# A change to a kernel

A Trainium2 kernel in raw Bass. Each change is traced through the code before it is run; then its result is given, and at the end why.

## The inputs

From the reference program:

~~~python
D_MODEL = 1024
BATCH = 1
SEQ = 512
DEPTH = 2
DEC_BATCH = 8
DEC_SEQ = 1
PAST_LEN = 4096
PAGE_SIZE = 128
N_EVEN = (DEPTH + 1) // 2
N_ODD = DEPTH // 2
CHUNK = 64
CONV_W = 4
EPS = 1e-6
DN_HEADS = 4
DN_DK = 128
DN_DV = 128
DN_QK = DN_HEADS * DN_DK
DN_V = DN_HEADS * DN_DV
DN_CONV_DIM = 2 * DN_QK + DN_V
SSM_HEADS = 8
SSM_P = 64
SSM_INNER = SSM_HEADS * SSM_P
SSM_GROUPS = 2
SSM_N = 128
SSM_CONV_DIM = SSM_INNER + 2 * SSM_GROUPS * SSM_N
MIX_EVEN = DN_V + SSM_INNER
IN_EVEN = DN_CONV_DIM + 2 * DN_HEADS + DN_V + SSM_INNER + SSM_CONV_DIM + SSM_HEADS
GLA_HEADS = 4
GLA_DK = 128
GLA_DV = 256
GLA_K = GLA_HEADS * GLA_DK
GLA_V = GLA_HEADS * GLA_DV
GLA_LR = 16
GLA_NORMALIZER = 16.0
IN_ODD = 2 * GLA_K + 2 * GLA_V + GLA_LR
PEER_HEADS = 8
PEER_DQ = 256
PEER_NKEYS = 128
PEER_TOPK = 16
PEER_N = PEER_NKEYS * PEER_NKEYS
PEER_BLOCK = 256
kernel_name = "hybrid_gdn_ssd_gla_peer_step"
~~~

The reference program's inputs, by name, type and shape:

~~~text
x_prompt: float32 [1, 512, 1024]
x_sample: float32 [8, 1, 1024]
state_dn_conv: float32 [1, 8, 3, 1536]
state_dn: float32 [1, 8, 4, 128, 128]
state_ssm_conv: float32 [1, 8, 3, 1024]
state_ssm: float32 [1, 8, 8, 64, 128]
state_gla: float32 [1, 8, 4, 128, 256]
ln_mix: float32 [2, 1024]
ln_ffn: float32 [2, 1024]
ln_final: float32 [1024]
w_in_even: float32 [1, 1024, 3600]
w_out_even: float32 [1, 1024, 1024]
dn_conv_w: float32 [1, 4, 1536]
dn_a_log: float32 [1, 4]
dn_dt_bias: float32 [1, 4]
dn_norm_w: float32 [1, 128]
ssm_conv_w: float32 [1, 4, 1024]
ssm_conv_b: float32 [1, 1024]
ssm_a_log: float32 [1, 8]
ssm_dt_bias: float32 [1, 8]
ssm_d: float32 [1, 8]
ssm_norm_w: float32 [1, 512]
w_in_odd: float32 [1, 1024, 3088]
gla_w_gate2: float32 [1, 16, 512]
gla_b_gate: float32 [1, 512]
gla_norm_w: float32 [1, 256]
w_out_odd: float32 [1, 1024, 1024]
peer_w_q: float32 [2, 1024, 2048]
peer_keys1: float32 [2, 8, 128, 128]
peer_keys2: float32 [2, 8, 128, 128]
peer_u: float32 [2, 16384, 1024]
peer_v: float32 [2, 16384, 1024]
~~~

## The kernel

This version passes the check below. Parts that the changes do not touch are left out, as marked.

~~~python
import concourse.bass as bass
from concourse import mybir
from contextlib import ExitStack
P = 128
D = 1024
KD = D // P
NP_TOK = 512
NS_TOK = 8
T = 520
EPS = 1e-6
NKEY = 128
TOPK = 16
PH = 8
NEXP = NKEY * NKEY
NPICK = PH * TOPK
RING = 7
SMALL = 8
DIAGS = 4
WSLOTS = 3
STEPS = 138
LEVELS = 7
GC = 32
BIG = 1e30
IDENT, ONES, CAUSAL, STRICT, LEVEL0 = 0, 1, 2, 3, 4
GLAMASK = LEVEL0 + LEVELS
NMASK = GLAMASK + 1
NLOADS = 12
GEMMS = [("even_in", 28), ("even_out", 8), ("query0", 16), ("odd_in", 24), ("odd_out", 8), ("query1", 16)]
BLOCKS = dict(GEMMS)
BASE = {name: sum(b for _, b in GEMMS[:k]) for k, (name, _) in enumerate(GEMMS)}
NBLOCKS = sum(BLOCKS.values())
S = 4
PAIR_AT = (0, 256)
PAIR_N = (256, 264)
MAXN = 264
TILE_AT = (0, 128, 256, 384, 512)
ROWS = (P, P, P, P, NS_TOK)
ORDER = [(name, p) for names in (("even_in", "even_out", "query0"), ("odd_in", "odd_out", "query1"))
         for p in range(2) for name in names]
FIRST_BLOCK = {k: sum(BLOCKS[n] for n, _ in ORDER[:i]) for i, k in enumerate(ORDER)}
UNITS = [(L, t) for L in range(2) for t in (0, 1, S, 2, 3)]
COUNT = [NS_TOK if t == S else NPICK for _, t in UNITS]
FIRST = [sum(COUNT[:u]) for u in range(len(UNITS) + 1)]
SHARE = {0: "00211111", 1: "11123100", 3: "01221112", 4: "22100000", 5: "01221111", 6: "11222100"}
WHICH = ((), (2,), (1, 3), (1, 2, 3), (0, 1, 2, 3))
ASIDE = [u in SHARE and 0 < k < COUNT[u] - 1 and k % 4 in WHICH[int(SHARE[u][k // 16])]
         for u in range(len(UNITS)) for k in range(COUNT[u])]
SUMMED = [sum(ASIDE[:g]) for g in range(len(ASIDE) + 1)]
TURNED = [g - n for g, n in enumerate(SUMMED)]
HAS_ASIDE = [any(ASIDE[FIRST[u]:FIRST[u + 1]]) for u in range(len(UNITS))]
HSLOT = (0, 1, 0, 1, 2)
BEFORE = {u: [v for v in range(u) if HSLOT[UNITS[v][1]] == HSLOT[UNITS[u][1]]][-1:] for u in range(len(UNITS))}
END = 1 << 30
EVEN_B, ODD_A, ODD_B = 0, 260, 521
RATE = {"even_in": 6, "even_out": 6, "query0": 6, "odd_in": 4, "odd_out": 4, "query1": 4}
LEAD = 2
TOPK_AT = [(-1, 1, -1), (0, 4, 127), (213, 6, 255), (229, 6, 263), (264, 5, 391),
           (432, 2, 519), (521, 5, 647), (732, 6, 775), (748, 6, 783), (785, 3, 911)]
def even_slot(p, off):
    return min(EVEN_B + off, FIRST[2] - 1) if p else -1
def odd_slot(p, off):
    return min(ODD_B + off, FIRST[7] - 1) if p else min(ODD_A + off, FIRST[5] - 1)
def topk_slot(u, off):
    at, _, limit = TOPK_AT[u]
    return -1 if u == 0 else min(at + off, limit)
def step_off(u, i):
    return 5 + i // TOPK_AT[u][1]
def done_off(name, j):
    return (KD * j + KD - 1) // RATE[name]
E_NORM, E_IN, E_GATE, E_L2, E_SCAN, E_SCAN_LEN = 0, 8, 46, 52, 56, 37
E_SAMPLE, E_MIX, E_OUT, E_QUERY = 130, 166, 173, 190
O_NORM, O_IN, O_GK, O_SCAN, O_SCAN_LEN = 0, 13, 62, 70, 18
O_SAMPLE = 106
O_MIX, O_OUT, O_QUERY = (107, 148), (115, 156), (137, 178)
class Strand:
    def __init__(self, work):
        self.work = work
        self.slot = next(work, END)
    def upto(self, now):
        while self.slot <= now:
            self.slot = next(self.work, END)
def build_program(nc, io):
    f32, u32 = mybir.dt.float32, mybir.dt.uint32
    ALU = mybir.AluOpType
    ACT = mybir.ActivationFunctionType
    X = mybir.AxisListType.X
    with ExitStack() as ctx:
        def sb(name, shape, dt=f32):
            return ctx.enter_context(nc.sbuf_tensor(name, shape, dt))
        sems = {}
        def sem(name):
            if name not in sems:
                sems[name] = ctx.enter_context(nc.semaphore(name))
            return sems[name]
# ... lines 95 to 98 left out
        iota = sb("iota", [P, TOPK])
# ... lines 100 to 110 left out
        ps = ctx.enter_context(nc.psum_tensor("ps", [P, 8, 512], f32))
# ... lines 112 to 114 left out
        def mask4(k):
            return masks[:, k:k + 1, :].to_broadcast([P, 4, P])
        def bank4(bank):
            return ps[:, bank, :].rearrange("p (h i) -> p h i", h=4)
# ... lines 119 to 122 left out
        picked = sb("picked", [P, 2, NPICK], u32)
        gates = sb("gates", [P, 2, NPICK])
        ids = sb("ids", [P, 2, NPICK])
# ... lines 126 to 135 left out
        KEEP = 8912
        keep = sb("keep", [P, KEEP])
        SCRATCH = 11400
        scratch = sb("scratch", [P, SCRATCH])
        class Region:
            def __init__(self, of, size, at=0):
                self.of, self.at, self.end = of, at, size
# ... lines 143 to 218 left out
        query = tk.take(2 * PH, MAXN)
        keys = tk.take(2 * PH, NKEY)
        score = tk.take(2 * PH, NKEY)
        eq = score.rearrange("p a b -> p (a b)").rearrange("p (h c) -> p h c", h=PH)
        cand_at = tk.at
        cand = tk.take(PH, TOPK * TOPK)
        late = Region(scratch, tk.at, cand_at)
        posu = late.take(PH, TOPK, dt=u32)
        posf = late.take(PH, TOPK)
        diff = late.take(PH, TOPK)
        ssum = late.take(PH)
        topv = tk.take(2 * PH, TOPK)
        topi = tk.take(2 * PH, TOPK, dt=u32)
        topf = tk.take(2 * PH, TOPK)
        bests = tk.take(PH, TOPK)
        bestj = tk.take(PH, TOPK, dt=u32)
        zq = Region(scratch, tk.at, cand_at).take(2 * PH, P)
# ... lines 236 to 257 left out
        FINAL = ((0, 256, 7, 792), (256, 128, 9, 916), (384, 136, 10, END - 1))
        def norm_no(k, p):
            return 8 + p if k == 4 else 4 * (k // 2) + 2 * p + k % 2
        def norm_cols(k, p):
            return FINAL[p][0:2] if k == 4 else (PAIR_AT[p], PAIR_N[p])
        def norm_slot(k, p):
            if k == 4:
                return lambda off: FINAL[p][3] + off if p < 2 else END - 1
            if k < 2:
                base = E_NORM if k == 0 else E_OUT
                return lambda off: even_slot(p, base + off)
            base = O_NORM if k == 2 else O_OUT[p]
            return lambda off: odd_slot(p, base + off)
        def square_off(k, c):
            return c if k % 2 == 0 else done_off(("even_out", "odd_out")[k // 2], c) + 1
        def even_scan(n):
            return lambda off: even_slot(n // 2, E_SCAN + E_SCAN_LEN * (n % 2) + off)
        def odd_scan(n):
            return lambda off: odd_slot(n // 2, O_SCAN + O_SCAN_LEN * (n % 2) + off)
        block = ctx.enter_context(nc.Block())
        @block.sync
        def _(sp):
            n = 0
            for dst, src in ((masks[:, :, :], io["masks"]), (xT[:, :, :], io["xT"]), (ln[:, :, :], io["ln"]),
# ... lines 282 to 285 left out
                             (a_log[:, :], io["a_log"].to_broadcast([P, 12]))):
                sp.dma_start(dst, src).then_inc(sem("params"), 16)
                n += 1
            assert n == NLOADS
# ... lines 290 to 297 left out
        def _(pool):
            LAG = RING
            def even(p):
                def at(off):
                    return even_slot(p, off + LAG)
# ... lines 303 to 335 left out
                if p:
                    pool.wait_ge(sem("even_stored"), 64)
                pool.dma_start(keys, io["keys"][0]).then_inc(sem("keys_loaded"), 16)
            def odd(p):
                def at(off):
                    return odd_slot(p, off + LAG)
# ... lines 342 to 361 left out
                pool.wait_ge(sem("h_ready"), norm_no(3, p) + 1)
                pool.dma_start(keys, io["keys"][1]).then_inc(sem("keys_loaded"), 16)
            def mixers():
                for layer in (even, odd):
                    for p in range(2):
                        yield from layer(p)
                for p in range(3):
                    yield norm_slot(4, p)(20 + LAG)
                    pool.wait_ge(sem("h_ready"), norm_no(4, p) + 1)
                    c0, n = norm_cols(4, p)
                    pool.dma_start(io["o_y"][:, :, c0:c0 + n], y_out[p]).then_inc(sem("y_stored"), 16)
            pool.iota(iota[:, :], pattern=[[1, TOPK]], base=0, channel_multiplier=0,
                      allow_small_or_imprecise_dtypes=True).then_inc(sem("iota_ready"), 1)
            front = Strand(mixers())
            front.upto(-1)
            for u, (L, t) in enumerate(UNITS):
                if t == S:
                    pool.wait_ge(sem("tail_chosen"), L + 1)
                else:
                    pool.wait_ge(sem("chosen"), u + 1)
                for k in range(COUNT[u]):
                    g = FIRST[u] + k
                    index = tail_pick[:, k:k + 1] if t == S else picked[:, HSLOT[t], k:k + 1]
                    if g >= RING and ASIDE[g - RING]:
                        pool.wait_ge(sem("side_done"), SUMMED[g - RING + 1])
                    elif g >= RING:
                        pool.wait_ge(sem("v_done"), TURNED[g - RING + 1])
                    pool.indirect_dma_start(
                        out=ring[:, g % RING, :], out_offset=None, in_=io["uv"][L],
                        in_offset=bass.IndirectOffsetOnAxis(ap=index, axis=0)).then_inc(sem(f"uv_loaded{g % RING}"), 16)
                    front.upto(g)
            front.upto(END - 1)
# ... lines 394 to 399 left out
        @block.tensor
        def _(pe):
            def mm(out, lhsT, rhs, start=True, stop=True):
                return pe.matmul(out, lhsT, rhs, start=start, stop=stop)
            def norm(k, p):
                n = norm_cols(k, p)[1]
                yield norm_slot(k, p)(square_off(k, KD - 1) + 1)
                pe.wait_ge(sem("squares_added"), (norm_no(k, p) + 1) * KD)
                mm(ps[:, 2, 0:n], ones, nacc[:, 0:n]).then_inc(sem("ssq_ready"), 1)
            def gemm(name, p, slot, off, norm):
                n = PAIR_N[p]
                yield slot(p, off)
                pe.wait_ge(sem("h_ready") if norm is not None else sem("mix_ready"),
                           norm_no(norm, p) + 1 if norm is not None else 2 * (name == "odd_out") + p + 1)
                for j in range(BLOCKS[name]):
                    b = FIRST_BLOCK[name, p] + j
                    for c in range(KD):
                        if (KD * j + c) % RATE[name] == 0:
                            yield slot(p, off + (KD * j + c) // RATE[name])
                        if c == 0:
                            pe.wait_ge(sem(f"w_loaded{b % WSLOTS}"), 16 * (b // WSLOTS + 1))
                            if b >= 2:
                                pe.wait_ge(sem("gemm_free"), b - 1)
                        last = mm(ps[:, 2 + b % 2, 0:n], wring[:, b % WSLOTS, c, :], hT[:, c, 0:n], c == 0, c == KD - 1)
                    last.then_inc(sem("gemm_done"), 1)
            def scan_even(n):
                slot = even_scan(n)
                at = 128 * (n % 2)
                def col(b):
                    return conv[:, b, at:at + P]
                yield slot(0)
                pe.wait_ge(sem("g_ready"), n // 2 + 1)
                pe.wait_ge(sem("even_group"), n + 1)
                pe.wait_ge(sem("l2_done"), 2 * (n // 2) + 2)
                for h in range(12):
# ... lines 435 to 527 left out
            ROW_BANK = (2, 3, 6, 7)
            def sample_even():
                def slot(off):
                    return even_slot(1, E_SAMPLE + 4 + off)
# ... lines 532 to 618 left out
            def scan_odd(n):
# ... lines 620 to 626 left out
                last.then_inc(sem("bt_mm"), 1)
                pe.wait_ge(sem("gemm_free"), FIRST_BLOCK["odd_in", n // 2] + BLOCKS["odd_in"])
                for b in range(8):
                    if b % 4 == 0:
# ... lines 631 to 664 left out
                def slot(off):
                    return odd_slot(1, O_SAMPLE + off + 2)
# ... lines 667 to 725 left out
            def mixers():
                pe.wait_ge(sem("params"), 16 * NLOADS)
                for layer in (even, odd):
                    for p in range(2):
                        yield from layer(p)
                for p in range(3):
                    yield from norm(4, p)
            def choice():
                for u, (L, t) in enumerate(UNITS):
                    rows, p = ROWS[t], t >= 2
                    at = TILE_AT[t] - PAIR_AT[p]
                    yield topk_slot(u, 0)
                    pe.wait_ge(sem("keys_loaded"), 16 * (2 * L + p + 1))
                    name = f"query{L}"
                    pe.wait_ge(sem("gemm_free"), FIRST_BLOCK[name, int(p)] + BLOCKS[name])
                    if u:
                        pe.wait_ge(sem("htok_ready"), u)
                    if t == 3:
                        pe.wait_ge(sem("dotted"), FIRST[u - 1])
                    if t == 2:
                        pe.wait_ge(sem("tail_chosen"), L + 1)
                    if t == S:
                        pe.wait_ge(sem("padded"), L + 1)
                    for k in range(2 * PH):
                        if k % 4 == 0:
                            yield topk_slot(u, k // 4)
                        if t == S:
                            last = mm(ps[:, 4, 0:NKEY], zq[:, k, :], keys[:, k, :], k == 0, k == 2 * PH - 1)
                            continue
                        last = mm(ps[0:rows, 4 + k // 4, (k % 4) * P:(k % 4 + 1) * P], query[:, k, at:at + rows], keys[:, k, :])
                    last.then_inc(sem("score_mm"), 1)
                    yield topk_slot(u, 5)
                    pe.wait_ge(sem("score_ready"), u + 1)
                    for c in range(KD):
                        last = pe.transpose(ps[0:rows, 4 + c // 4, (c % 4) * P:(c % 4 + 1) * P], hT[:, c, at:at + rows], ident)
                    last.then_inc(sem("htok_mm"), 1)
                    if t == S:
                        yield topk_slot(u, 7)
                        pe.wait_ge(sem("halves_ready"), L + 1)
                        for side in range(2):
                            last = mm(ps[R64, 6, side * 2 * TOPK:(side + 1) * 2 * TOPK], side_sel[side], s_top)
                        last.then_inc(sem("halves_mm"), 1)
                        yield topk_slot(u, 13)
# ... lines 769 to 772 left out
            def spread(L, b):
                if b >= 2:
                    pe.wait_ge(sem("dotted"), FIRST[5 * L + 2] + b - 1)
                for h in range(2):
                    last = mm(ps[:, 4 + 2 * (b % 2) + h, :], ident[0:NS_TOK, b:b + 1].to_broadcast([NS_TOK, P]),
                              htok[0:NS_TOK, 2, 512 * h:512 * h + 512])
                last.then_inc(sem("spread"), 1)
# ... lines 780 to 817 left out
        def _(act):
            def f(out, in_, func, **k):
                return act.activation(out, in_, func, **k)
            def square(k, p, c):
                c0, n = norm_cols(k, p)
                q = norm_no(k, p)
                if k == 4:
                    act.wait_ge(sem("added"), FINAL[p][2])
                elif k % 2:
                    act.wait_ge(sem("gemm_free"), FIRST_BLOCK[("even_out", "odd_out")[k // 2], p] + c + 1)
                elif k:
                    act.wait_ge(sem("added"), (2, 5)[p])
                if q * KD + c > 1:
                    act.wait_ge(sem("squares_added"), q * KD + c - 1)
                f(nsq[:, c % 2, 0:n], xT[:, c, c0:c0 + n], ACT.Square).then_inc(sem("squares_ready"), 1)
            def root(k, p):
                n = norm_cols(k, p)[1]
                act.wait_ge(sem("ssq_ready"), norm_no(k, p) + 1)
                f(nrt[:, 0:n], ps[:, 2, 0:n], ACT.Sqrt, scale=1.0 / D, bias=eps[:, 0:1]).then_inc(sem("root_ready"), 1)
            def norm(k, p):
                slot = norm_slot(k, p)
                for c in range(KD):
                    yield slot(square_off(k, c))
                    square(k, p, c)
                yield slot(square_off(k, KD - 1) + 2)
                root(k, p)
            def copy(name, p, j, dst):
                b = FIRST_BLOCK[name, p] + j
                act.wait_ge(sem("gemm_done"), b + 1)
                f(dst, ps[:, 2 + b % 2, 0:PAIR_N[p]], ACT.Copy).then_inc(sem("gemm_free"), 1)
            def query_copies(L, p, slot, off):
                for j in range(2 * PH):
                    yield slot(p, off + done_off(f"query{L}", j) + 1)
                    if p and j == 0:
                        for name, count in ((("even_stored", 64),), (("gla_chunk_stored0", 32), ("gla_chunk_stored1", 32)))[L]:
                            act.wait_ge(sem(name), count)
                    copy(f"query{L}", p, j, query[:, j, 0:PAIR_N[p]])
            def roots(count, out, in_, scale, e):
                act.wait_ge(sem("sums_ready"), count)
                f(out, in_, ACT.Sqrt, scale=scale, bias=eps[:, e:e + 1]).then_inc(sem("roots_ready"), 1)
            def scan_even(n):
                slot = even_scan(n)
                yield slot(5)
                act.wait_ge(sem("dec_ready"), n + 1)
                f(dec, dec, ACT.Exp).then_inc(sem("dec_exp"), 1)
                f(egc, gct, ACT.Exp)
                f(erow, ps[:, 2:5, :].rearrange("p b (h i) -> p (b h) i", h=4), ACT.Exp).then_inc(sem("erow_ready"), 1)
                for l in range(1, LEVELS):
                    yield slot(12 + 3 * (l - 1))
                    act.wait_ge(sem("vt_mm"), 6 * n + l)
                    f(vt, bank4(2), ACT.Copy).then_inc(sem("vt_ready"), 1)
                yield slot(29)
                act.wait_ge(sem("wt_mm"), n + 1)
                f(wt, bank4(7), ACT.Copy, scale=-1.0).then_inc(sem("wt_ready"), 1)
                yield slot(30)
                act.wait_ge(sem("vn_mm"), n + 1)
                f(vn, bank4(2), ACT.Copy).then_inc(sem("vn_ready"), 1)
            def even(p):
                n = PAIR_N[p]
# ... lines 877 to 890 left out
                yield even_slot(p, E_IN + done_off("even_in", 27) + 2)
                act.wait_ge(sem("gemm_free"), FIRST_BLOCK["even_in", p] + 28)
                f(gz[:, :, 0:n], gz[:, :, 0:n], ACT.Silu).then_inc(sem("gz_ready"), 1)
                if p:
# ... lines 895 to 935 left out
            def scan_odd(n):
                slot = odd_scan(n)
                yield slot(1)
                act.wait_ge(sem("dm_ready"), n + 1)
                f(e_q, dm, ACT.Exp)
                f(e_k, dm, ACT.Exp, scale=-1.0)
                f(e_b, bt, ACT.Exp)
                f(dl, dl, ACT.Exp).then_inc(sem("exps_ready"), 1)
                yield slot(3)
                act.wait_ge(sem("v_mm"), n + 1)
                f(vtok, ps[:, 3:5, :].rearrange("p b (v i) -> p (b v) i", v=4), ACT.Copy).then_inc(sem("vtok_ready"), 1)
            def odd(p):
                n = PAIR_N[p]
# ... lines 949 to 954 left out
                act.wait_ge(sem("glr_ones"), p + 1)
                f(glrT[0:16, 0:n], ps[0:16, 4, 0:n], ACT.Copy).then_inc(sem("glr_ready"), 1)
                yield odd_slot(p, O_GK + 4)
                act.wait_ge(sem("gk_abs"), p + 1)
# ... lines 959 to 968 left out
                for i in range(2):
                    yield from scan_odd(2 * p + i)
                    if i == 0:
                        yield odd_scan(2 * p)(8)
                        act.wait_ge(sem("gemm_free"), FIRST_BLOCK["odd_in", p] + 24)
                        f(oproj[:, 16:24, 0:n], oproj[:, 16:24, 0:n], ACT.Silu).then_inc(sem("gz_ready"), 1)
                yield odd_slot(p, O_MIX[p])
# ... lines 976 to 984 left out
            def mixers():
                act.wait_ge(sem("params"), 16 * NLOADS)
                act.wait_ge(sem("eps_ready"), 1)
                for layer in (even, odd):
                    for p in range(2):
                        yield from layer(p)
                for p in range(3):
                    yield from norm(4, p)
            def choice():
                for u, (L, t) in enumerate(UNITS):
                    rows = ROWS[t]
                    if t == S:
                        yield topk_slot(u, 0)
                        act.wait_ge(sem("zeroed"), L + 1)
                        f(zq_own, query[:, :, 256:264], ACT.Copy).then_inc(sem("padded"), 1)
                    yield topk_slot(u, 4)
                    act.wait_ge(sem("score_mm"), u + 1)
                    if u:
                        act.wait_ge(sem("chosen"), u)
                    if t == S:
                        f(s_score, ps[:, 4, 0:NKEY], ACT.Copy).then_inc(sem("score_ready"), 1)
                    else:
                        f(score.rearrange("p (b k) i -> p b (k i)", b=4), ps[:, 4:8, :], ACT.Copy).then_inc(sem("score_ready"), 1)
                    yield topk_slot(u, 6)
                    act.wait_ge(sem("htok_mm"), u + 1)
                    for v in BEFORE[u]:
                        act.wait_ge(sem("dotted"), FIRST[v + 1])
                    f(htok[0:rows, HSLOT[t], :].rearrange("p (b i) -> p b i", b=2), ps[0:rows, 4:6, :], ACT.Copy)\
                        .then_inc(sem("htok_ready"), 1)
                    yield topk_slot(u, 10 if t == S else step_off(u, 122))
                    act.wait_ge(sem("best_diff"), u + 1)
                    v = s_diff[R64] if t == S else diff
# ... lines 1017 to 1020 left out
            for u, (L, t) in enumerate(UNITS):
                for k in range(COUNT[u]):
# ... lines 1023 to 1027 left out
                    gate = tail_gate[:, k:k + 1] if t == S else gates[:, HSLOT[t], k:k + 1]
                    f(gated[:, s:s + 1], act_v[:, s:s + 1], ACT.Copy, scale=gate).then_inc(sem("gated"), 1)
                    if not ASIDE[g]:
                        act.wait_ge(sem("gated"), g + 1)
# ... lines 1032 to 1036 left out
                        else:
                            dst, src = diag[:, d % DIAGS, :], ident
                        f(dst, src, ACT.Copy, scale=gated[:, s:s + 1]).then_inc(sem("weighed"), 1)
                    front.upto(g)
                    choose.upto(g)
# ... lines 1042 to 1046 left out
                rows = ROWS[t]
                f(otok[0:rows].rearrange("p (b i) -> p b i", b=2), ps[0:rows, 0:2, :], ACT.Copy).then_inc(sem("otok_ready"), 1)
            front.upto(END - 1)
        @block.vector
        def _(dve):
            tt, stt, tsc, cp = dve.tensor_tensor, dve.scalar_tensor_tensor, dve.tensor_scalar, dve.tensor_copy
            SUB, ADD, MUL = ALU.subtract, ALU.add, ALU.mult
            scale = float(P) ** -0.5
            def signal(name):
                dve.drain()
                dve.sem_inc(sem(name), 1)
            def bc(v, n):
                return v.rearrange("p (k a) -> p k a", a=1).to_broadcast([P, v.shape[1], n])
            def at_end(v):
                return v[:, :, P - 1:P]
            def add_square(k, p, c):
                n = norm_cols(k, p)[1]
                dve.drain()
                dve.wait_ge(sem("squares_ready"), norm_no(k, p) * KD + c + 1)
                if c == 0:
                    cp(nacc[:, 0:n], nsq[:, 0, 0:n]).then_inc(sem("squares_added"), 1)
                else:
                    tt(nacc[:, 0:n], nacc[:, 0:n], nsq[:, c % 2, 0:n], ADD).then_inc(sem("squares_added"), 1)
            def scale_rows(k, p):
                c0, n = norm_cols(k, p)
# ... lines 1072 to 1075 left out
                if k == 0 and p or k == 2:
                    dve.wait_ge(sem("htok_mm"), (2, None, 5, 7)[k + p - (k == 0)] if k else 2)
                dve.reciprocal(nrt[:, 0:n], nrt[:, 0:n])
                dve.drain()
# ... lines 1080 to 1085 left out
            def norm(k, p):
                slot = norm_slot(k, p)
                for c in range(KD):
                    yield slot(square_off(k, c) + 1)
                    add_square(k, p, c)
                yield from scale_rows(k, p)
            def residual(name, p, k):
                c0, n = PAIR_AT[p], PAIR_N[p]
                slot = norm_slot(k, p)
                for j in range(KD):
# ... lines 1096 to 1098 left out
                    x = xT[:, j, c0:c0 + n]
                    tt(x, ps[:, 2 + b % 2, 0:n], x, ADD).then_inc(sem("gemm_free"), 1)
                    if j:
                        add_square(k, p, j - 1)
# ... lines 1103 to 1105 left out
            def conv_block(p, j):
                b = FIRST_BLOCK["even_in", p] + j
                dve.wait_ge(sem("gemm_free"), b + 1)
                x = stage[:, j % 2, :]
                y = conv[:, j, 0:256]
# ... lines 1111 to 1122 left out
                def wcol(k):
                    return conv_w[:, :, k:k + 1].to_broadcast([P, 20, NS_TOK])
# ... lines 1125 to 1135 left out
            def l2_scale(p, r):
                n = PAIR_N[p]
                for b in range(0, 4, 2):
                    yield even_slot(p, E_L2 + 2 + 2 * r + b // 2)
                    if b == 0:
                        dve.wait_ge(sem("roots_ready"), 4 * p + r + 1)
                    v = sq8[:, 4 * r + b:4 * r + b + 2, 0:n]
                    dve.reciprocal(v, v)
                    dve.drain()
                    x = conv[:, 4 * r + b:4 * r + b + 2, 0:n]
                    tt(x, x, v, MUL)
                signal("l2_done")
# ... lines 1148 to 1161 left out
            def gates_even_end(p):
                count = 2 + p
                r = slice(2 * p, 2 * p + count)
                dve.wait_ge(sem("gates_act"), p + 1)
                tt(g_sp[:, r], g_sp[:, r], g_abs[:, r], ADD)
                if p == 0:
                    tsc(neg_a, neg_a, -1.0, None, MUL)
                dve.drain()
                tt(g12[:, r], g_sp[:, r, 0:12], neg_a.rearrange("p (a c) -> p a c", a=1).to_broadcast([P, count, 12]), MUL)
                signal("g_ready")
            def scan_even(n):
                slot = even_scan(n)
                at = 128 * (n % 2)
                def cols(a, b):
                    return conv[:, a:b, at:at + P]
                b_n, d_n = beta[:, n, :], g_sp[:, n, 4:12]
# ... lines 1178 to 1182 left out
                dve.drain()
                tsc(dec, dec, 0.0, None, ALU.min).then_inc(sem("dec_ready"), 1)
                tt(kb, cols(4, 8), bank4(6), MUL).then_inc(sem("kb_ready"), 1)
                yield slot(6)
                dve.wait_ge(sem("erow_ready"), n + 1)
# ... lines 1188 to 1252 left out
            ROW_BANK = (2, 3, 6, 7)
            def sample_even():
                def slot(off):
                    return even_slot(1, E_SAMPLE + 4 + off)
                S_ = slice(256, 264)
# ... lines 1258 to 1395 left out
            def chunks(v):
                return v.rearrange("p h (c i) -> p (h c) i", i=GC)
# ... lines 1398 to 1434 left out
            def sample_odd():
                def slot(off):
                    return odd_slot(1, O_SAMPLE + off + 2)
                yield slot(0)
                tsc(sm_q, oproj[:, 0:4, 256:264], scale, None, MUL).then_inc(sem("sm_q_ready"), 1)
                dve.wait_ge(sem("sm_alpha"), 1)
                for q in range(4):
# ... lines 1442 to 1476 left out
            def odd(p):
                yield from norm(2, p)
                dve.memset(glrT[0:17, :], 1.0)
                signal("glr_ones")
                yield from gates_odd(p)
                for i in range(2):
                    yield from scan_odd(2 * p + i)
                if p:
                    yield from sample_odd()
                yield from mix_odd(p)
                yield from residual("odd_out", p, 3)
# ... lines 1488 to 1497 left out
                    for p in range(2):
                        yield from layer(p)
                for p in range(3):
                    yield from norm(4, p)
            def topk_step(u, i):
                L, t = UNITS[u]
                rows = ROWS[t]
                R = slice(0, rows)
                if i == 0:
                    dve.wait_ge(sem("score_ready"), u + 1)
                if i < 80:
                    part, k = divmod(i, 16)
                    src, vals, idx = score[R, k, :], topv[R, k, :], topi[R, k, :]
                elif 82 <= i < 122:
                    part, k = divmod(i - 82, 8)
                    src, vals, idx = cand[R, k, :], bests[R, k, :], bestj[R, k, :]
                else:
                    part, k = None, 0
                if k == 0:
                    dve.drain()
# ... lines 1518 to 1566 left out
                elif i == 137:
                    dve.sem_inc(sem("chosen"), 1)
            def best16(vals, idx, src):
                dve.max(vals[:, 0:8], src)
                dve.drain()
                dve.max_index(idx[:, 0:8], vals[:, 0:8], src)
                dve.drain()
                dve.match_replace(out=src, in_to_replace=vals[:, 0:8], in_values=src, imm_value=-3e38)
                dve.drain()
                dve.max(vals[:, 8:16], src)
                dve.drain()
                dve.max_index(idx[:, 8:16], vals[:, 8:16], src)
                dve.drain()
            def sample_choice(u, L):
                yield topk_slot(u, 0)
                dve.memset(zq, 0.0).then_inc(sem("zeroed"), 1)
                yield topk_slot(u, 5)
                dve.wait_ge(sem("score_ready"), u + 1)
                best16(s_top[:, 0:TOPK], s_topi, s_score)
                cp(s_top[:, TOPK:2 * TOPK], s_topi).then_inc(sem("halves_ready"), 1)
                yield topk_slot(u, 8)
                dve.wait_ge(sem("halves_mm"), L + 1)
                cp(s_side[R64], ps[R64, 6, 0:4 * TOPK].rearrange("p (s f a) -> p s f a", s=2, f=2))
                dve.drain()
                tt(s_cand[R64], s_side[R64, 0, 0, :].rearrange("p (a b) -> p a b", b=1).to_broadcast([64, TOPK, TOPK]),
                   s_side[R64, 1, 0:1, :].to_broadcast([64, TOPK, TOPK]), ADD)
                dve.drain()
                yield topk_slot(u, 9)
                best16(s_best[R64], s_bestj[R64], s_cand[R64].rearrange("p a b -> p (a b)"))
                tt(s_diff[R64], s_best[R64], s_best[R64, 0:1].to_broadcast([64, TOPK]), SUB).then_inc(sem("best_diff"), 1)
                yield topk_slot(u, 10)
                for side, (op, by) in enumerate(((ALU.logical_shift_right, 4), (ALU.bitwise_and, 15))):
                    tsc(s_posu[R64], s_bestj[R64], by, None, op)
                    dve.drain()
                    cp(s_posf[R64], s_posu[R64])
                    dve.drain()
                    tt(s_eq[R64], s_posf[R64].rearrange("p (k a) -> p k a", a=1).to_broadcast([64, TOPK, TOPK]),
                       iota[R64].rearrange("p (k a) -> p k a", k=1).to_broadcast([64, TOPK, TOPK]), ALU.is_equal)
                    dve.drain()
                    tt(s_eq[R64], s_eq[R64], s_side[R64, side, 1:2, :].to_broadcast([64, TOPK, TOPK]), MUL)
                    dve.drain()
                    dve.reduce_sum(s_id[R64, side, :], s_eq[R64], axis=X)
                dve.drain()
                stt(s_id[R64, 0, :], s_id[R64, 0, :], float(NKEY), s_id[R64, 1, :], MUL, ADD)
                yield topk_slot(u, 11)
                dve.wait_ge(sem("best_exp"), u + 1)
                dve.reduce_sum(s_sum[R64], s_diff[R64], axis=X)
                dve.drain()
                dve.reciprocal(s_sum[R64], s_sum[R64])
                dve.drain()
                tsc(s_id[R64, 1, :], s_diff[R64], s_sum[R64, 0:1], None, MUL)
                dve.drain()
                for side in range(2):
                    tt(ids[R64, side, :].rearrange("p (h k) -> p h k", h=PH),
                       s_id[R64, side:side + 1, :].to_broadcast([64, PH, TOPK]),
                       own_head.rearrange("p (h a) -> p h a", a=1).to_broadcast([64, PH, TOPK]), MUL)
                signal("chosen")
                yield topk_slot(u, 14)
                dve.wait_ge(sem("tail_mm"), L + 1)
                for v in BEFORE[u]:
                    dve.wait_ge(sem("gated"), FIRST[v + 1])
                cp(tail_pick[:, :], ps[:, 7, 0:NS_TOK])
                cp(tail_gate[:, :], ps[:, 7, NS_TOK:2 * NS_TOK])
                signal("tail_chosen")
            def choice():
                for u, (L, t) in enumerate(UNITS):
                    if u == 0:
                        dve.wait_ge(sem("iota_ready"), 1)
                    if t == S:
                        yield from sample_choice(u, L)
                        continue
                    for i in range(STEPS):
                        yield topk_slot(u, step_off(u, i))
                        topk_step(u, i)
            def add_v(g):
                u = [v for v in range(len(UNITS)) if FIRST[v] <= g][-1]
                weight = gated[:, g % SMALL:g % SMALL + 1]
                dve.wait_ge(sem("gated"), g + 1)
                if SUMMED[g] == SUMMED[FIRST[u]]:
                    if u:
                        dve.wait_ge(sem("out_mm"), u)
                    last = tsc(otok[:, :], ring[:, g % RING, D:2 * D], weight, None, MUL)
                else:
                    dve.wait_ge(sem("side_done"), SUMMED[g])
                    last = stt(otok[:, :], ring[:, g % RING, D:2 * D], weight, otok[:, :], MUL, ADD)
                last.then_inc(sem("side_done"), 1)
            def join_out(u):
                dve.wait_ge(sem("v_done"), TURNED[FIRST[u + 1]])
                dve.wait_ge(sem("side_done"), SUMMED[FIRST[u + 1]])
                x = otok.rearrange("p (b i) -> p b i", b=2)
                tt(x, x, ps[:, 0:2, :], ADD).then_inc(sem("otok_ready"), 1)
            def add_out(u):
                dve.wait_ge(sem("out_mm"), u + 1)
                t = UNITS[u][1]
                x = xT[:, :, TILE_AT[t]:TILE_AT[t] + ROWS[t]]
                if t == S:
                    y = ps[:, 0, 0:KD * NS_TOK].rearrange("p (c b) -> p c b", c=KD)
                else:
                    y = ps[:, 0:2, :].rearrange("p b (c i) -> p (b c) i", c=4)
                tt(x, x, y, ADD).then_inc(sem("added"), 1)
            front, choose = Strand(mixers()), Strand(choice())
            front.upto(-1)
            choose.upto(-1)
            for u, (L, t) in enumerate(UNITS):
# ... lines 1671 to 1677 left out
                for k in range(COUNT[u]):
# ... lines 1679 to 1686 left out
                    if t == S:
                        x = x.rearrange("p (b i) -> p b i", b=2)
                    stt(x, x, 1.0, h, MUL, MUL, accum_out=pre[:, g % SMALL:g % SMALL + 1]).then_inc(sem("dotted"), 1)
                    if g >= 2 and ASIDE[g - 2] and not (t == S and k == 0):
                        add_v(g - 2)
# ... lines 1692 to 1699 left out
INPUTS = dict(
# ... lines 1701 to 1706 left out
OUTPUTS = dict(
    o_y=(P, KD, T), o_conv_p=(P, 3, 20), o_conv_s=(P, 3, 20, NS_TOK), o_dn=(P, 9, 512), o_ssm=(P, 9, 512),
    o_gla=(P, 9, 1024))
def constant_masks():
    import numpy as np
    r, c = np.arange(P)[:, None], np.arange(P)[None, :]
    m = [r == c, r == r + 0 * c, c >= r, c > r]
    for l in range(LEVELS):
        s = 1 << l
        m.append((r // (2 * s) == c // (2 * s)) & (r // s < c // s))
    m.append((r // GC == c // GC) & (c >= r))
    return np.ascontiguousarray(np.stack(m, axis=1).astype(np.float32))
def packing():
    import numpy as np
    r = np.arange(P)[:, None]
    c = np.arange(64)[None, :]
    sides = [(r // 8 == 2 * (c // 8) + side) & (r % 8 == c % 8) for side in range(2)]
    j = np.arange(8)[None, :]
    return np.ascontiguousarray(np.concatenate(sides + [r // 8 == j, r % 8 == j], axis=1).astype(np.float32))
def kernel(**inp):
# ... lines 1727 to 1729 left out
    A = {k: np.asarray(v) for k, v in inp.items()}
    f = np.ascontiguousarray
    def rows(w):
        return w.reshape(KD, P, -1).transpose(1, 0, 2)
    def blocks(w):
        return w.reshape(KD, P, -1, P).transpose(2, 1, 0, 3).reshape(-1, P, D)
    def cols(v):
        return v.reshape(-1, P).T
    we, wo = A["w_in_even"][0], A["w_in_odd"][0]
# ... lines 1739 to 1742 left out
    keys = [np.stack([A["peer_keys1"][l], A["peer_keys2"][l]], axis=1).reshape(16, NKEY, P).transpose(2, 0, 1)
            for l in range(2)]
# ... lines 1745 to 1775 left out
    io = {k: nc.dram_tensor("in_" + k, s, f32, kind="ExternalInput").ap() for k, s in INPUTS.items()}
    for k, s in INPUTS.items():
        assert ins[k].shape == s and ins[k].dtype == np.float32, (k, ins[k].shape, s)
    io.update({k: nc.dram_tensor("out_" + k, s, f32, kind="ExternalOutput").ap() for k, s in OUTPUTS.items()})
# ... lines 1780 to 1793 left out
~~~

## The check

Each version is built for the chip and then run in the instruction-level simulator with its race detector on. The run must end, and the outputs must be finite and agree with the reference within bounds. A version can fail by a data race, a semaphore race, a deadlock, NaN or inf, wrong values, a read of memory that it has not written, or a refusal by the build. The simulator fills memory that was never written with NaN and refuses most reads of bytes that still belong to an earlier tile.

## Change 1, to the kernel above

~~~diff
--- before.py
+++ after.py
@@ -50,6 +50,9 @@
 HAS_ASIDE = [any(ASIDE[FIRST[u]:FIRST[u + 1]]) for u in range(len(UNITS))]
 HSLOT = (0, 1, 0, 1, 2)
 BEFORE = {u: [v for v in range(u) if HSLOT[UNITS[v][1]] == HSLOT[UNITS[u][1]]][-1:] for u in range(len(UNITS))}
+GROUP = 2
+def score_no(u, h=PH - 1):
+    return h + 1 if u == 0 else PH + u
 END = 1 << 30
 EVEN_B, ODD_A, ODD_B = 0, 260, 521
 RATE = {"even_in": 6, "even_out": 6, "query0": 6, "odd_in": 4, "odd_out": 4, "query1": 4}
@@ -377,10 +380,12 @@
             for u, (L, t) in enumerate(UNITS):
                 if t == S:
                     pool.wait_ge(sem("tail_chosen"), L + 1)
-                else:
+                elif u:
                     pool.wait_ge(sem("chosen"), u + 1)
                 for k in range(COUNT[u]):
                     g = FIRST[u] + k
+                    if u == 0 and k % (GROUP * TOPK) == 0:
+                        pool.wait_ge(sem("first_picked"), k // (GROUP * TOPK) + 1)
                     index = tail_pick[:, k:k + 1] if t == S else picked[:, HSLOT[t], k:k + 1]
                     if g >= RING and ASIDE[g - RING]:
                         pool.wait_ge(sem("side_done"), SUMMED[g - RING + 1])
@@ -406,6 +411,12 @@
                 yield norm_slot(k, p)(square_off(k, KD - 1) + 1)
                 pe.wait_ge(sem("squares_added"), (norm_no(k, p) + 1) * KD)
                 mm(ps[:, 2, 0:n], ones, nacc[:, 0:n]).then_inc(sem("ssq_ready"), 1)
+            def first_scores(h):
+                pe.wait_ge(sem("keys_loaded"), 16)
+                pe.wait_ge(sem("gemm_free"), FIRST_BLOCK["query0", 0] + 2 * h + 2)
+                for k in (2 * h, 2 * h + 1):
+                    last = mm(ps[:, 4 + k // 4, (k % 4) * P:(k % 4 + 1) * P], query[:, k, 0:P], keys[:, k, :])
+                last.then_inc(sem("score_mm"), 1)
             def gemm(name, p, slot, off, norm):
                 n = PAIR_N[p]
                 yield slot(p, off)
@@ -422,6 +433,11 @@
                                 pe.wait_ge(sem("gemm_free"), b - 1)
                         last = mm(ps[:, 2 + b % 2, 0:n], wring[:, b % WSLOTS, c, :], hT[:, c, 0:n], c == 0, c == KD - 1)
                     last.then_inc(sem("gemm_done"), 1)
+                    if (name, p) == ("query0", 0) and j % 2 == 1:
+                        if j > 1:
+                            first_scores(j // 2 - 1)
+                        if j == BLOCKS[name] - 1:
+                            first_scores(j // 2)
             def scan_even(n):
                 slot = even_scan(n)
                 at = 128 * (n % 2)
@@ -746,16 +762,17 @@
                         pe.wait_ge(sem("tail_chosen"), L + 1)
                     if t == S:
                         pe.wait_ge(sem("padded"), L + 1)
-                    for k in range(2 * PH):
-                        if k % 4 == 0:
-                            yield topk_slot(u, k // 4)
-                        if t == S:
-                            last = mm(ps[:, 4, 0:NKEY], zq[:, k, :], keys[:, k, :], k == 0, k == 2 * PH - 1)
-                            continue
-                        last = mm(ps[0:rows, 4 + k // 4, (k % 4) * P:(k % 4 + 1) * P], query[:, k, at:at + rows], keys[:, k, :])
-                    last.then_inc(sem("score_mm"), 1)
+                    if u:
+                        for k in range(2 * PH):
+                            if k % 4 == 0:
+                                yield topk_slot(u, k // 4)
+                            if t == S:
+                                last = mm(ps[:, 4, 0:NKEY], zq[:, k, :], keys[:, k, :], k == 0, k == 2 * PH - 1)
+                                continue
+                            last = mm(ps[0:rows, 4 + k // 4, (k % 4) * P:(k % 4 + 1) * P], query[:, k, at:at + rows], keys[:, k, :])
+                        last.then_inc(sem("score_mm"), 1)
                     yield topk_slot(u, 5)
-                    pe.wait_ge(sem("score_ready"), u + 1)
+                    pe.wait_ge(sem("score_ready"), score_no(u))
                     for c in range(KD):
                         last = pe.transpose(ps[0:rows, 4 + c // 4, (c % 4) * P:(c % 4 + 1) * P], hT[:, c, at:at + rows], ident)
                     last.then_inc(sem("htok_mm"), 1)
@@ -845,6 +862,10 @@
                 b = FIRST_BLOCK[name, p] + j
                 act.wait_ge(sem("gemm_done"), b + 1)
                 f(dst, ps[:, 2 + b % 2, 0:PAIR_N[p]], ACT.Copy).then_inc(sem("gemm_free"), 1)
+            def first_scores(h):
+                act.wait_ge(sem("score_mm"), score_no(0, h))
+                f(score[:, 2 * h:2 * h + 2, :].rearrange("p k i -> p (k i)"),
+                  ps[:, 4 + h // 2, (h % 2) * 2 * P:(h % 2 + 1) * 2 * P], ACT.Copy).then_inc(sem("score_ready"), 1)
             def query_copies(L, p, slot, off):
                 for j in range(2 * PH):
                     yield slot(p, off + done_off(f"query{L}", j) + 1)
@@ -852,6 +873,11 @@
                         for name, count in ((("even_stored", 64),), (("gla_chunk_stored0", 32), ("gla_chunk_stored1", 32)))[L]:
                             act.wait_ge(sem(name), count)
                     copy(f"query{L}", p, j, query[:, j, 0:PAIR_N[p]])
+                    if L == 0 and p == 0 and j >= 4 and j % 2 == 0:
+                        first_scores(j // 2 - 2)
+                if L == 0 and p == 0:
+                    first_scores(PH - 2)
+                    first_scores(PH - 1)
             def roots(count, out, in_, scale, e):
                 act.wait_ge(sem("sums_ready"), count)
                 f(out, in_, ACT.Sqrt, scale=scale, bias=eps[:, e:e + 1]).then_inc(sem("roots_ready"), 1)
@@ -998,12 +1024,12 @@
                         act.wait_ge(sem("zeroed"), L + 1)
                         f(zq_own, query[:, :, 256:264], ACT.Copy).then_inc(sem("padded"), 1)
                     yield topk_slot(u, 4)
-                    act.wait_ge(sem("score_mm"), u + 1)
                     if u:
+                        act.wait_ge(sem("score_mm"), score_no(u))
                         act.wait_ge(sem("chosen"), u)
                     if t == S:
                         f(s_score, ps[:, 4, 0:NKEY], ACT.Copy).then_inc(sem("score_ready"), 1)
-                    else:
+                    elif u:
                         f(score.rearrange("p (b k) i -> p b (k i)", b=4), ps[:, 4:8, :], ACT.Copy).then_inc(sem("score_ready"), 1)
                     yield topk_slot(u, 6)
                     act.wait_ge(sem("htok_mm"), u + 1)
@@ -1504,7 +1530,7 @@
                 rows = ROWS[t]
                 R = slice(0, rows)
                 if i == 0:
-                    dve.wait_ge(sem("score_ready"), u + 1)
+                    dve.wait_ge(sem("score_ready"), score_no(u))
                 if i < 80:
                     part, k = divmod(i, 16)
                     src, vals, idx = score[R, k, :], topv[R, k, :], topi[R, k, :]
@@ -1577,11 +1603,55 @@
                 dve.drain()
                 dve.max_index(idx[:, 8:16], vals[:, 8:16], src)
                 dve.drain()
+            def first_choice(h):
+                dve.wait_ge(sem("score_ready"), score_no(0, h + GROUP - 1))
+                halves, heads = range(2 * h, 2 * h + 2 * GROUP), range(h, h + GROUP)
+                for src, vals, idx, rows in ((score, topv, topi, halves), (cand, bests, bestj, heads)):
+                    for k in rows:
+                        dve.max(vals[:, k, 0:8], src[:, k, :])
+                    dve.drain()
+                    for k in rows:
+                        dve.max_index(idx[:, k, 0:8], vals[:, k, 0:8], src[:, k, :])
+                    dve.drain()
+                    for k in rows:
+                        dve.match_replace(out=src[:, k, :], in_to_replace=vals[:, k, 0:8], in_values=src[:, k, :], imm_value=-3e38)
+                    dve.drain()
+                    for k in rows:
+                        dve.max(vals[:, k, 8:16], src[:, k, :])
+                    dve.drain()
+                    for k in rows:
+                        dve.max_index(idx[:, k, 8:16], vals[:, k, 8:16], src[:, k, :])
+                    dve.drain()
+                    if src is score:
+                        cp(topf[:, 2 * h:2 * h + 2 * GROUP], topi[:, 2 * h:2 * h + 2 * GROUP])
+                        v = topv[:, 2 * h:2 * h + 2 * GROUP].rearrange("p (h s) a -> p h s a", s=2)
+                        for j in range(GROUP):
+                            tt(cand[:, h + j].rearrange("p (a b) -> p a b", a=TOPK),
+                               v[:, j, 0, :].rearrange("p (a b) -> p a b", b=1).to_broadcast([P, TOPK, TOPK]),
+                               v[:, j, 1:2, :].to_broadcast([P, TOPK, TOPK]), ADD)
+                        dve.drain()
+                H, cols = slice(h, h + GROUP), slice(h * TOPK, (h + GROUP) * TOPK)
+                e = eq[:, H].rearrange("p h (k a) -> p (h k) a", a=TOPK)
+                for side, (op, by) in enumerate(((ALU.logical_shift_right, 4), (ALU.bitwise_and, 15))):
+                    tsc(posu[:, H], bestj[:, H], by, None, op)
+                    dve.drain()
+                    cp(posf[:, H], posu[:, H])
+                    dve.drain()
+                    tt(e, posf[:, H].rearrange("p h (k a) -> p (h k) a", a=1).to_broadcast([P, GROUP * TOPK, TOPK]),
+                       iota[:, :].rearrange("p (k a) -> p k a", k=1).to_broadcast([P, GROUP * TOPK, TOPK]), ALU.is_equal)
+                    dve.drain()
+                    for j in range(GROUP):
+                        e3 = eq[:, h + j].rearrange("p (k a) -> p k a", a=TOPK)
+                        tt(e3, e3, topf[:, 2 * (h + j) + side:2 * (h + j) + side + 1, :].to_broadcast([P, TOPK, TOPK]), MUL)
+                    dve.drain()
+                    dve.reduce_sum(ids[:, side, cols], e, axis=X)
+                dve.drain()
+                stt(picked[:, 0, cols], ids[:, 0, cols], float(NKEY), ids[:, 1, cols], MUL, ADD).then_inc(sem("first_picked"), 1)
             def sample_choice(u, L):
                 yield topk_slot(u, 0)
                 dve.memset(zq, 0.0).then_inc(sem("zeroed"), 1)
                 yield topk_slot(u, 5)
-                dve.wait_ge(sem("score_ready"), u + 1)
+                dve.wait_ge(sem("score_ready"), score_no(u))
                 best16(s_top[:, 0:TOPK], s_topi, s_score)
                 cp(s_top[:, TOPK:2 * TOPK], s_topi).then_inc(sem("halves_ready"), 1)
                 yield topk_slot(u, 8)
@@ -1635,9 +1705,14 @@
                     if t == S:
                         yield from sample_choice(u, L)
                         continue
+                    if u == 0:
+                        yield topk_slot(u, 0)
+                        for h in range(0, PH, GROUP):
+                            first_choice(h)
                     for i in range(STEPS):
-                        yield topk_slot(u, step_off(u, i))
-                        topk_step(u, i)
+                        if u or i == 122 or i > 133:
+                            yield topk_slot(u, step_off(u, i))
+                            topk_step(u, i)
             def add_v(g):
                 u = [v for v in range(len(UNITS)) if FIRST[v] <= g][-1]
                 weight = gated[:, g % SMALL:g % SMALL + 1]
~~~

### Trace

1. The hunks, in order.
 - Constants: `GROUP = 2`; `score_no(u, h)` gives `h + 1` for u = 0 and `PH + u` otherwise.
 - Pool: for u = 0 the wait on `chosen` becomes `first_picked` at k = 0, 32, 64, 96.
 - PE `first_scores(h)`: two matmuls into PSUM bank `4 + k // 4`, read from `query` and `keys`, increments `score_mm`.
 - PE `gemm`: calls it inside `("query0", 0)` after odd j.
 - PE `choice`: score matmuls only for u > 0; the transposes wait for `score_no(u)`.
 - ACT `first_scores(h)`: copies 256 columns of bank `4 + h // 2` to `score`, increments `score_ready`.
 - ACT `query_copies`: calls it after even j from 4, and twice after the loop.
 - ACT `choice`: u = 0 loses its score copy.
 - DVE: `topk_step` and `sample_choice` wait for `score_no`; `first_choice(h)` works on two heads; `choice` keeps only steps 122 and 134 to 137 for u = 0.

2. Do the semaphore counts agree? `score_mm` gets 8 increments for u = 0 (h = 0..7), then one per unit. `score_no(0)` = 8, `score_no(1)` = 9, `score_no(9)` = 17. ACT waits `score_mm` ≥ 1 for h = 0, ≥ 4 for h = 3, ≥ 8 for h = 7. `score_ready` follows the same count, from ACT alone. DVE waits `score_no(0, h + GROUP - 1)`: 2, 4, 6, 8 for h = 0, 2, 4, 6. The counts match, and each semaphore has one incrementing engine.

3. Can Pool read an index too early? `k // 32 + 1` gives 1, 2, 3, 4 at k = 0, 32, 64, 96. `first_choice(h)` writes `picked[:, 0, cols]` with columns 0:32, 32:64, 64:96, 96:128, and the increment sits on that `stt`. Column k is therefore covered by the wait before it. At k = 7 Pool also waits for `v_done` or `side_done`, which needs DVE to get past its whole choice; DVE does not wait for those while choosing, so no cycle appears. Closed.

4. Does removing `chosen` for u = 0 expose the gates? The gates come from the last DVE steps, partly left out, ahead of the dots in DVE's program. Pool no longer transfers that order, but the gated product follows `dotted`, also from DVE. The printed step 137 still raises `chosen`. The gate write lies in left-out lines; nothing printed breaks the order.

5. Do the overlays hurt the group-wise selection? `eq` is `score` viewed as eight heads of 256. `eq[:, h:h+2]` covers `score[:, 2h:2h+4]`, the halves that this group has just used; ACT writes later halves only. `late` starts at `cand_at`: `posu` takes columns 0..127 of `cand`, `posf` 128..255, `diff` 256..383. The first two lie in `cand` head 0, dead after group h = 0; `diff` lies in head 1, written at step 122 after all groups. For h = 2, `cand[:, 2]` starts at 512, clear of all three. Drains stand between dependent DVE instructions, as the Trainium skill's Vector page requires for same-engine reads after writes. Closed.

6. Are `query` and `keys` written before PE reads them? For h, PE waits `gemm_free` ≥ F + 2h + 2, F being `FIRST_BLOCK["query0", 0]`; that means copies 0..2h+1 have completed. `keys_loaded` ≥ 16 covers the first keys load. Both operands are SBUF and the output is fp32 PSUM, 128 columns, within one bank. Each matmul starts and stops its own sum, so clearing the bank's bits harms nothing. Closed.

7. Can the interleaving deadlock? PE runs h = 0 after j = 3, h = 1 after j = 5, up to h = 5 after j = 13, then h = 6 and 7 after j = 15. ACT reads h = 0 after copy 4, h = 5 after copy 14, then 6 and 7 after copy 15. ACT's read of h = 0 needs `score_mm` 1, issued by PE before gemm block 4, which copy 4 has already awaited. PE's h = 7 needs copy 15, which ACT makes before it waits for h = 6. No cycle.

8. Who shares a bank? h = 0 and 1 use bank 4, 2 and 3 bank 5, 4 and 5 bank 6, 6 and 7 bank 7; the even head takes columns 0..255, the odd one 256..511. All 128 partitions are used, so the quadrants coincide. What stops PE from writing the odd head while ACT reads the even one? PE's only waits in `first_scores` are `keys_loaded` and `gemm_free`; `score_ready`, which ACT's score copy raises, is not among them. The removed arrangement issued all sixteen matmuls before its `score_mm` increment, and ACT read `ps[:, 4:8, :]` only after that.

9. First pair, h = 0 and 1: ACT reads bank 4 after copy 4. PE writes bank 4 again after gemm block 5, with `gemm_free` ≥ F + 4, which copies 0..3 satisfy. The read follows copy 4, so neither of these waits covers it. Eight matmuls of block 5 usually stand between them, so overlap in time is only possible here. For h = 2 and 3 the shape repeats.

10. Last pair, h = 6 and 7: after block 15, PE issues h = 6, raises `score_mm` to 7, then waits `gemm_free` ≥ F + 16. That value is raised by ACT's copy 15. ACT's next instructions are `first_scores(6)`: wait `score_mm` ≥ 7 and read `ps[:, 7, 0:256]`. The very increment that releases PE to write `ps[:, 7, 256:512]` comes immediately before ACT's read of bank 7. If PE's h = 6 matmuls finish before copy 15 does, both start together; if later, h = 7 follows h = 6 directly on PE while score count 7 releases ACT. Either way the read and the write of bank 7 are side by side with no wait between them.

11. Do disjoint columns excuse this? The Trainium skill's PSUM page states that a TensorE write and a ScalarE read in one bank and quadrant collide even at disjoint columns, and that the guard must go by bank and quadrant. The columns do not save it.

12. Remaining places: the transposes into banks 4 and 5 wait `score_ready` ≥ 8, so every ACT score read is past. For u = 1 ACT waits `score_mm` ≥ 9 and `chosen` ≥ 1 before rewriting `score`. Both close.

13. Weighing: the counts, picks, overlays and operands hold in the printed lines. The finding is unordered PE and ACT access to one PSUM bank, possible at the earlier pairs and set up nearly back to back at h = 6 and 7. No deadlock or refusal precedes it. The forecast is a failure by a PSUM bank conflict; the doubt left is whether the detector counts disjoint columns of one bank.

Verdict before the run: it fails with a data race (chance of passing: 22 in 100).

### Result

The version failed with a data race.

~~~text
PsumBankConflict: PSUM bank conflict (core 0): Activation READ(ps) and the earlier PE WRITE(ps) both use PSUM bank 4, partitions 0-31, and nothing orders them: the earlier instruction is PE instruction #684 and engine Activation is only synchronized with PE instructions through #674.
Prior Instruction I-5594 :  PE Matmult out=[dt.float32@ps_set+2432:[[4096, 128], [1, 128]]] in=[dt.float32@scratch_set+4608:[[11400, 128], [1, 128]], dt.float32@scratch_set+792:[[11400, 128], [1, 128]]] start_tensor_calc=True stop_tensor_calc=True tile_size=(128, 128) tile_position=(0, 0)  update:S[score_mm]++1
Current Instruction I-11531 : ACT Activation wait:S[score_mm]>=1 out=[dt.float32@scratch_set+6272:[[11400, 128], [1, 256]]] in=[dt.float32@ps_set+2048:[[4096, 128], [1, 256]], 0, 1, 0] func=ActivationFunctionType.Copy  update:S[score_ready]++1
~~~

## Trying a fix

Step 9 found it. PE #684 is h = 1's second matmul, k = 3: `ps_set+2432` is bank 4, column 384, query offset 792 = 3 · 264. ACT's h = 0 read at 2048 waits only for `score_mm` 1; it must await the pair's second count.

~~~diff
--- before.py
+++ after.py
@@ -864,5 +864,5 @@
                 f(dst, ps[:, 2 + b % 2, 0:PAIR_N[p]], ACT.Copy).then_inc(sem("gemm_free"), 1)
             def first_scores(h):
-                act.wait_ge(sem("score_mm"), score_no(0, h))
+                act.wait_ge(sem("score_mm"), score_no(0, h | 1))
                 f(score[:, 2 * h:2 * h + 2, :].rearrange("p k i -> p (k i)"),
                   ps[:, 4 + h // 2, (h % 2) * 2 * P:(h % 2 + 1) * 2 * P], ACT.Copy).then_inc(sem("score_ready"), 1)
~~~

ACT now waits for 2, 4, 6 or 8, so both heads' writes to a bank precede either read. The new risk is a cycle. After copies 4, 8 and 12 ACT waits for scores following blocks 5, 9 and 13, which need only copies through 3, 7 and 11; score 8 needs copy 15, already issued. No cycle appears, and counts and space stay unchanged. A hidden fault in the selection or its left-out steps is the main doubt. Chance of passing: 85 in 100.

The patched version passed the check.

The run confirms that making ACT wait for both heads' writes to a bank clears the conflict without a deadlock; a chip did not run it. The patch cures the fault and keeps the group-wise choice. It gives up ACT reading an even head before its odd head is scored, and holds the next query copy behind that wait. PE could instead wait for `score_ready` of head h − 1 before each odd h; no run tested that.

## Why change 1 failed

The deciding rule is in the message and in the Trainium skill's PSUM page: guard by bank and quadrant, since disjoint columns still collide. A chip would be harmed (error 1004, wrong reads) whenever the two overlap in time; not run. Before the change, all sixteen matmuls preceded one `score_mm` increment, and ACT's read of the four banks followed it.

The trace in hindsight. Steps 8 and 9 decided it and hold: the first finds the shared banks without a `score_ready` wait, the second names the reported pair. Step 10's pair, on bank 7, has the same gap, but the message does not show it; the patched version orders both. Step 5 overstates the Vector page: for a same-engine read after a write that page names a semaphore, an intervening DVE instruction or strict ordering as what removes the stale read. Step 13's doubt is settled: the checker objects to disjoint columns of one bank. Step 9's "usually stand between them" is a timing guess. Step 4, on the gates, and step 5, on `diff` at step 122, rested partly on left-out lines.

To carry over. When one batch of PSUM matmuls is split into pieces that are evacuated one by one, check for each piece that another engine's read of a neighbouring piece in the same bank and quadrant is ordered with its write, even at disjoint columns.
